# Row pitch of the split activation tiles in SBUF and the buffer count of the diagonal scratch tile

A Trainium2 kernel in Tile, reviewed for correctness before it was run.

## The reference

~~~python
import math
import jax, jax.numpy as jnp
from jax import lax
import numpy as np
D_MODEL = 1024
BATCH = 1
SEQ = 512
DEPTH = 2
RET_HEADS = 4
RET_DK = 128
RET_DV = 128
RET_CHUNK = 128
RET_THETA = 10000.0
DIL_HEADS = 8
DIL_DH = 64
DIL_PATTERNS = ((128, 1), (512, 4), (2048, 16))
DIL_BLOCK = 128
ROPE_THETA = 500000.0
ROT_DIM = DIL_DH // 4
GLA_HEADS = 4
GLA_DK = (D_MODEL // 2) // GLA_HEADS
GLA_DV = D_MODEL // GLA_HEADS
GLA_LOWRANK = 16
GLA_TAU = 16.0
GLA_CHUNK = 64
FFN_HIDDEN = 2816
EPS = 1e-6
EVEN_SIZES = (RET_HEADS * RET_DK, RET_HEADS * RET_DK, RET_HEADS * RET_DV, RET_HEADS * RET_DV,
              DIL_HEADS * DIL_DH, DIL_HEADS * DIL_DH, DIL_HEADS * DIL_DH)
EVEN_IN = sum(EVEN_SIZES)
EVEN_MIX = RET_HEADS * RET_DV + DIL_HEADS * DIL_DH
GLA_SIZES = (GLA_HEADS * GLA_DK, GLA_HEADS * GLA_DK, GLA_HEADS * GLA_DV, GLA_HEADS * GLA_DV, GLA_LOWRANK)
GLA_IN = sum(GLA_SIZES)
GLA_MIX = GLA_HEADS * GLA_DV
kernel_name = "hybrid_retention_dilated_gla_macaron"
def _split(p, sizes):
    out, start = [], 0
    for s in sizes:
        out.append(p[..., start:start + s])
        start += s
    return out
def _rmsnorm(x, g):
    xf = x.astype(jnp.float32)
    y = xf * lax.rsqrt(jnp.mean(xf * xf, axis=-1, keepdims=True) + EPS)
    return (y * g.astype(jnp.float32)).astype(x.dtype)
def _head_norm(o):
    mu = jnp.mean(o, axis=-1, keepdims=True)
    var = jnp.mean(jnp.square(o - mu), axis=-1, keepdims=True)
    return (o - mu) * lax.rsqrt(var + EPS)
def _swiglu(h, wg, wu, wd):
    return (jax.nn.silu(h @ wg) * (h @ wu)) @ wd
def _rotary(x, inv_freq):
    rot = 2 * inv_freq.shape[0]
    pos = jnp.arange(x.shape[1], dtype=jnp.float32)
    ang = pos[:, None] * inv_freq[None, :]
    cos = jnp.cos(ang)[None, :, None, :].astype(x.dtype)
    sin = jnp.sin(ang)[None, :, None, :].astype(x.dtype)
    x1 = x[..., :rot // 2]
    x2 = x[..., rot // 2:rot]
    return jnp.concatenate([x1 * cos - x2 * sin, x2 * cos + x1 * sin, x[..., rot:]], axis=-1)
def _retention(q, k, v):
    B, S, H, Dk = q.shape
    Dv = v.shape[-1]
    C = RET_CHUNK
    N = S // C
    log_g = jnp.log(1.0 - 2.0 ** (-5.0 - jnp.arange(H, dtype=jnp.float32)))
    to_chunks = lambda t: t.reshape(B, N, C, H, t.shape[-1]).transpose(0, 3, 1, 2, 4)
    qc, kc, vc = to_chunks(q), to_chunks(k), to_chunks(v)
    i = jnp.arange(C, dtype=jnp.float32)
    rel = i[:, None] - i[None, :]
    dmask = jnp.where(rel >= 0, jnp.exp(log_g[:, None, None] * jnp.maximum(rel, 0.0)), 0.0)
    scores = jnp.einsum('bhnid,bhnjd->bhnij', qc, kc) * dmask[None, :, None]
    inner = jnp.einsum('bhnij,bhnje->bhnie', scores, vc)
    k_dec = kc * jnp.exp(log_g[:, None] * (C - 1 - i))[None, :, None, :, None]
    kv = jnp.einsum('bhnjd,bhnje->nbhde', k_dec, vc)
    chunk_decay = jnp.exp(log_g * C)[None, :, None, None]
    def step(s, kv_n):
        return s * chunk_decay + kv_n, s
    _, s_prev = lax.scan(step, jnp.zeros((B, H, Dk, Dv), jnp.float32), kv)
    q_dec = qc * jnp.exp(log_g[:, None] * (i + 1.0))[None, :, None, :, None]
    cross = jnp.einsum('bhnid,nbhde->bhnie', q_dec, s_prev)
    o = inner + cross
    return o.transpose(0, 2, 3, 1, 4).reshape(B, S, H, Dv)
def _dilated_branch(q, k, v, window, dil):
    B, S, H, Dh = q.shape
    L = S // dil
    W = window // dil
    c = DIL_BLOCK
    nb = -(-L // c)
    Lp = nb * c
    def split(t):
        return t.reshape(B, L, dil, H, Dh).transpose(0, 2, 3, 1, 4).reshape(B * dil, H, L, Dh)
    qs = jnp.pad(split(q), ((0, 0), (0, 0), (0, Lp - L), (0, 0))).reshape(B * dil, H, nb, c, Dh)
    def kblocks(t):
        t = jnp.pad(split(t), ((0, 0), (0, 0), (c, Lp - L), (0, 0))).reshape(B * dil, H, nb + 1, c, Dh)
        return jnp.concatenate([t[:, :, :-1], t[:, :, 1:]], axis=3)
    kb, vb = kblocks(k), kblocks(v)
    s = jnp.einsum('zhnqd,zhnkd->zhnqk', qs, kb).astype(jnp.float32) * (Dh ** -0.5)
    qi = jnp.arange(c)[:, None]
    kj = jnp.arange(2 * c)[None, :]
    dist = qi + c - kj
    blk = jnp.arange(nb)[:, None, None]
    valid = (dist >= 0) & (dist <= W) & (blk * c + kj - c >= 0)
    s = jnp.where(valid, s, -jnp.inf)
    m = jnp.max(s, axis=-1, keepdims=True)
    p = jnp.exp(s - m)
    l = jnp.sum(p, axis=-1, keepdims=True)
    o = jnp.einsum('zhnqk,zhnkd->zhnqd', p, vb.astype(jnp.float32)) / l
    lse = (m + jnp.log(l))[..., 0]
    o = o.reshape(B, dil, H, Lp, Dh)[:, :, :, :L].transpose(0, 3, 1, 2, 4).reshape(B, S, H, Dh)
    lse = lse.reshape(B, dil, H, Lp)[..., :L].transpose(0, 3, 1, 2).reshape(B, S, H)
    return o, lse
def _dilated_attention(q, k, v):
    outs, lses = [], []
    for window, dil in DIL_PATTERNS:
        o, lse = _dilated_branch(q, k, v, window, dil)
        outs.append(o)
        lses.append(lse)
    w = jax.nn.softmax(jnp.stack(lses, axis=0), axis=0)
    return jnp.sum(w[..., None] * jnp.stack(outs, axis=0), axis=0)
def _retention_dilated_mixer(h, w_in, w_out):
    B, S, _ = h.shape
    rq, rk, rv, rg, dq, dk, dv = _split(h @ w_in, EVEN_SIZES)
    ret_freq = RET_THETA ** (-jnp.linspace(0.0, 1.0, RET_DK // 2, dtype=jnp.float32))
    rq = _rotary(rq.reshape(B, S, RET_HEADS, RET_DK), ret_freq).astype(jnp.float32)
    rk = _rotary(rk.reshape(B, S, RET_HEADS, RET_DK), ret_freq).astype(jnp.float32) * (RET_DK ** -0.5)
    rv = rv.reshape(B, S, RET_HEADS, RET_DV).astype(jnp.float32)
    o_r = _head_norm(_retention(rq, rk, rv)).reshape(B, S, RET_HEADS * RET_DV)
    o_r = o_r * jax.nn.silu(rg.astype(jnp.float32))
    rope_freq = ROPE_THETA ** (-jnp.arange(0, ROT_DIM, 2, dtype=jnp.float32) / ROT_DIM)
    dq = _rotary(dq.reshape(B, S, DIL_HEADS, DIL_DH), rope_freq)
    dk = _rotary(dk.reshape(B, S, DIL_HEADS, DIL_DH), rope_freq)
    dv = dv.reshape(B, S, DIL_HEADS, DIL_DH)
    o_d = _dilated_attention(dq, dk, dv).reshape(B, S, DIL_HEADS * DIL_DH)
    cat = jnp.concatenate([o_r.astype(h.dtype), o_d.astype(h.dtype)], axis=-1)
    return cat @ w_out
def _gla(q, k, v, log_a):
    B, S, H, Dk = q.shape
    Dv = v.shape[-1]
    C = GLA_CHUNK
    N = S // C
    to_chunks = lambda t: t.reshape(B, N, C, H, t.shape[-1]).transpose(0, 3, 1, 2, 4)
    qc, kc, vc, lac = to_chunks(q), to_chunks(k), to_chunks(v), to_chunks(log_a)
    b = jnp.cumsum(lac, axis=3)
    b_last = b[:, :, :, -1:]
    q_t = qc * jnp.exp(b)
    k_t = kc * jnp.exp(-b)
    causal = jnp.tril(jnp.ones((C, C), dtype=bool))
    scores = jnp.where(causal, jnp.einsum('bhnid,bhnjd->bhnij', q_t, k_t), 0.0)
    inner = jnp.einsum('bhnij,bhnje->bhnie', scores, vc)
    kv = jnp.einsum('bhnjd,bhnje->nbhde', kc * jnp.exp(b_last - b), vc)
    decay = jnp.exp(b_last[:, :, :, 0]).transpose(2, 0, 1, 3)
    def step(s, inp):
        kv_n, d_n = inp
        return s * d_n[..., None] + kv_n, s
    _, s_prev = lax.scan(step, jnp.zeros((B, H, Dk, Dv), jnp.float32), (kv, decay))
    cross = jnp.einsum('bhnid,nbhde->bhnie', q_t, s_prev)
    o = inner + cross
    return o.transpose(0, 2, 3, 1, 4).reshape(B, S, H, Dv)
def _gla_mixer(h, w_in, w_a2, b_a, w_out):
    B, S, _ = h.shape
    q, k, v, r, a_low = _split(h @ w_in, GLA_SIZES)
    log_a = jax.nn.log_sigmoid((a_low @ w_a2 + b_a).astype(jnp.float32)) / GLA_TAU
    q = q.reshape(B, S, GLA_HEADS, GLA_DK).astype(jnp.float32) * (GLA_DK ** -0.5)
    k = k.reshape(B, S, GLA_HEADS, GLA_DK).astype(jnp.float32)
    v = v.reshape(B, S, GLA_HEADS, GLA_DV).astype(jnp.float32)
    log_a = log_a.reshape(B, S, GLA_HEADS, GLA_DK)
    o = _head_norm(_gla(q, k, v, log_a)).reshape(B, S, GLA_MIX)
    o = o * jax.nn.silu(r.astype(jnp.float32))
    return o.astype(h.dtype) @ w_out
def setup_inputs(seed: int = 0) -> dict:
    key = jax.random.key(seed)
    ks = jax.random.split(key, 24)
    n_even = (DEPTH + 1) // 2
    n_odd = DEPTH // 2
    f32 = jnp.float32
    def w(k, shape, fan_in):
        return jax.random.normal(k, shape, f32) * (fan_in ** -0.5)
    def gain(k, shape):
        return 1.0 + 0.05 * jax.random.normal(k, shape, f32)
    return {
        "x": jax.random.normal(ks[0], (BATCH, SEQ, D_MODEL), f32),
        "ffn_pre_norm": gain(ks[1], (DEPTH, D_MODEL)),
        "ffn_pre_w_gate": w(ks[2], (DEPTH, D_MODEL, FFN_HIDDEN), D_MODEL),
        "ffn_pre_w_up": w(ks[3], (DEPTH, D_MODEL, FFN_HIDDEN), D_MODEL),
        "ffn_pre_w_down": w(ks[4], (DEPTH, FFN_HIDDEN, D_MODEL), FFN_HIDDEN),
        "mix_norm": gain(ks[5], (DEPTH, D_MODEL)),
        "ab_w_in": w(ks[6], (n_even, D_MODEL, EVEN_IN), D_MODEL),
        "ab_w_out": w(ks[7], (n_even, EVEN_MIX, D_MODEL), EVEN_MIX),
        "gla_w_in": w(ks[8], (n_odd, D_MODEL, GLA_IN), D_MODEL),
        "gla_w_a2": w(ks[9], (n_odd, GLA_LOWRANK, GLA_HEADS * GLA_DK), GLA_LOWRANK),
        "gla_b_a": 0.1 * jax.random.normal(ks[10], (n_odd, GLA_HEADS * GLA_DK), f32),
        "gla_w_out": w(ks[11], (n_odd, GLA_MIX, D_MODEL), GLA_MIX),
        "ffn_post_norm": gain(ks[12], (DEPTH, D_MODEL)),
        "ffn_post_w_gate": w(ks[13], (DEPTH, D_MODEL, FFN_HIDDEN), D_MODEL),
        "ffn_post_w_up": w(ks[14], (DEPTH, D_MODEL, FFN_HIDDEN), D_MODEL),
        "ffn_post_w_down": w(ks[15], (DEPTH, FFN_HIDDEN, D_MODEL), FFN_HIDDEN),
        "final_norm": gain(ks[16], (D_MODEL,)),
    }
def reference(x, ffn_pre_norm, ffn_pre_w_gate, ffn_pre_w_up, ffn_pre_w_down, mix_norm,
              ab_w_in, ab_w_out, gla_w_in, gla_w_a2, gla_b_a, gla_w_out,
              ffn_post_norm, ffn_post_w_gate, ffn_post_w_up, ffn_post_w_down, final_norm):
    for l in range(DEPTH):
        h = _rmsnorm(x, ffn_pre_norm[l])
        x = x + 0.5 * _swiglu(h, ffn_pre_w_gate[l], ffn_pre_w_up[l], ffn_pre_w_down[l])
        h = _rmsnorm(x, mix_norm[l])
        if l % 2 == 0:
            x = x + _retention_dilated_mixer(h, ab_w_in[l // 2], ab_w_out[l // 2])
        else:
            x = x + _gla_mixer(h, gla_w_in[l // 2], gla_w_a2[l // 2], gla_b_a[l // 2], gla_w_out[l // 2])
        h = _rmsnorm(x, ffn_post_norm[l])
        x = x + 0.5 * _swiglu(h, ffn_post_w_gate[l], ffn_post_w_up[l], ffn_post_w_down[l])
    return _rmsnorm(x, final_norm)
_drawn_inputs = setup_inputs
def setup_inputs(seed=0):
    import zlib
    import numpy as np
    out = dict(_drawn_inputs(seed))
    spreads = {}
    factors = {'gla_b_a': 2.693}
    for name, (base, spread) in spreads.items():
        noise = np.random.default_rng([zlib.crc32(name.encode()), seed]).standard_normal(out[name].shape)
        drawn = base * np.exp(spread * noise) if base else spread * noise
        out[name] = __import__('jax').numpy.asarray(drawn.astype(out[name].dtype))
    for name, factor in factors.items():
        out[name] = (out[name] * factor).astype(out[name].dtype)
    return out
~~~

## The kernel before

This version passed the check below.

~~~python
import math
from contextlib import ExitStack, contextmanager
import numpy as np
import concourse.bacc as bacc
import concourse.bass as bass
import concourse.tile as tile
from concourse import mybir
from concourse._compat import with_exitstack
from concourse.bass_utils import run_bass_kernel_spmd
F32 = mybir.dt.float32
F32R = mybir.dt.float32r
AF = mybir.ActivationFunctionType
ALU = mybir.AluOpType
AX = mybir.AxisListType
PSUM = bass.MemoryType.PSUM
P = 128
T = 512
NT = T // P
D = 1024
KD = D // P
FF = 2816
KF = FF // P
EPS = 1e-6
WC = 1024
LOOK = 3
HELD = 4
PASS3 = 0.65
DOWN_SPLIT = ((0, 8), (8, 15), (15, 22))
RET_HEADS, RET_DK = 4, 128
DIL_HEADS, DIL_DH = 8, 64
GLA_HEADS, GLA_DK, GLA_DV = 4, 128, 256
GLA_LOW = 16
GLA_TAU = 16.0
BIG = 1.0e30
def split2(x):
    return x.rearrange("p (a b) -> p a b", b=P)
class Trunk:
    def __init__(self, ctx, tc, a):
        self.tc, self.nc, self.a = tc, tc.nc, a
        pool = lambda name, **kw: ctx.enter_context(tc.tile_pool(name=name, **kw))
        self.const = pool("const", bufs=1)
        self.keep = pool("keep", bufs=1)
        self.xg = pool("xg", bufs=KD)
        self.wpool = pool("wpool", bufs=4)
        self.misc = pool("misc", bufs=1)
        self.n = 0
        self.plan, self.ready, self.pending = [], [], []
    def uid(self, s):
        self.n += 1
        return f"{s}_{self.n}"
    @contextmanager
    def banks(self, **tags):
        with self.tc.tile_pool(name=self.uid("ps"), bufs=1, space=PSUM, reuse_waits="tile") as self.ps:
            self.tags = tags
            yield
    def psum(self, tag):
        return self.ps.tile([P, T], F32, tag=tag, name=self.uid(tag), bufs=self.tags[tag])
    def t2k(self, pool, tag, dtype=F32, bufs=None, shape=None):
        kw = {} if bufs is None else {"bufs": bufs}
        return pool.tile(shape or [P, T], dtype, tag=tag, name=self.uid(tag), **kw)
    def weights(self):
        while self.plan and len(self.ready) <= LOOK:
            self.ready.append(self.load_w(*self.plan.pop(0)))
        return self.ready.pop(0)
    def load_w(self, src, cols):
        nc = self.nc
        raw = self.t2k(self.wpool, "wraw", shape=[P, WC], bufs=2)
        nc.sync.dma_start(out=raw[:, :cols], in_=src)
        hi = self.t2k(self.wpool, "whi", F32R, shape=[P, WC])
        lo = self.t2k(self.wpool, "wlo", F32R, shape=[P, WC])
        self.halved = nc.scalar.copy(out=hi[:, :cols], in_=raw[:, :cols]).ins
        nc.vector.tensor_tensor(out=lo[:, :cols], in0=raw[:, :cols], in1=hi[:, :cols].bitcast(F32), op=ALU.subtract)
        return hi, lo
    def hook(self):
        if self.pending:
            with self.tc.issue_after(self.last):
                self.pending.pop(0)()
    def fill(self, filler, us):
        while us > 0:
            t = next(filler, None)
            if t is None:
                return
            us -= t
    def weave(self, main, filler):
        for us in main:
            self.fill(filler, us)
    def halves(self, pool, tag, src, bufs):
        nc = self.nc
        hi = self.t2k(pool, tag + "h", F32R, bufs)
        lo = self.t2k(pool, tag + "l", F32R, bufs)
        nc.scalar.copy(out=hi, in_=src)
        nc.vector.tensor_tensor(out=lo, in0=src, in1=hi.bitcast(F32), op=ALU.subtract)
        return hi, lo
    def mm3(self, out, w, x, first, last):
        mm = self.nc.tensor.matmul
        mm(out, lhsT=w[0], rhs=x[0], start=first, stop=False)
        mm(out, lhsT=w[0], rhs=x[1], start=False, stop=False)
        self.last = mm(out, lhsT=w[1], rhs=x[0], start=False, stop=last).ins
    def setup(self):
        nc, a = self.nc, self.a
        self.ones = self.const.tile([P, P], F32, name="ones")
        nc.vector.memset(self.ones, 1.0)
        self.ones_r = self.const.tile([P, P], F32R, name="ones_r")
        nc.vector.tensor_copy(out=self.ones_r, in_=self.ones)
        self.mhalf = self.const.tile([P, 8], F32, name="mhalf")
        nc.vector.memset(self.mhalf, -0.5)
        nc.scalar.copy(out=self.t2k(self.misc, "warm", shape=[P, 8]), in_=self.mhalf)
        self.gain = self.const.tile([P, 7 * KD], F32, name="gain")
        nc.scalar.dma_start(out=self.gain, in_=a["gains"])
        self.ident = self.const.tile([P, P], F32, name="ident")
        nc.scalar.dma_start(out=self.ident, in_=a["ident"])
        self.x = [self.keep.tile([P, T], F32, name=f"x{k}", tag=f"x{k}") for k in range(KD)]
        self.h = []
        for k in range(KD):
            nc.sync.dma_start(out=self.x[k], in_=a["x"][:, k, :])
            self.scaled(k, 0)
            if k == 0:
                self.ready.append(self.load_w(*self.plan.pop(0)))
        for _ in range(2):
            self.ready.append(self.load_w(*self.plan.pop(0)))
        with self.tc.tile_pool(name="start", bufs=1, reuse_waits="tile") as pool:
            parts = []
            with self.tc.issue_after(self.halved):
                for k in range(KD):
                    sq = self.t2k(pool, f"sq{k}")
                    nc.scalar.activation(out=sq, in_=self.x[k], func=AF.Square)
                    if k % (KD // 2) == 0:
                        parts.append(sq)
                    else:
                        (nc.vector if k < KD // 2 else nc.gpsimd).tensor_tensor(out=parts[-1], in0=parts[-1], in1=sq, op=ALU.add)
            nc.gpsimd.tensor_tensor(out=parts[0], in0=parts[0], in1=parts[1], op=ALU.add)
        self.pending = [lambda: None, lambda: None, lambda: self.stats_cols(parts[:1]), self.stats_rows]
    def scaled(self, k, idx):
        nc = self.nc
        g = self.gain[:, idx * KD + k: idx * KD + k + 1]
        hi = self.t2k(self.xg, "xgh", F32R)
        lo = self.t2k(self.xg, "xgl", F32R)
        nc.scalar.activation(out=hi, in_=self.x[k], func=AF.Copy, scale=g)
        nc.vector.scalar_tensor_tensor(out=lo, in0=self.x[k], scalar=g, in1=hi.bitcast(F32), op0=ALU.mult, op1=ALU.subtract)
        if k == 0:
            self.h = []
        self.h.append((hi, lo))
    def prep(self, k, idx):
        self.scaled(k, idx)
        self.squares(k)
    def squares(self, k):
        nc = self.nc
        sq = self.t2k(self.misc, "sqa") if k == 0 else self.t2k(self.misc, "sq", bufs=2)
        nc.scalar.activation(out=sq, in_=self.x[k], func=AF.Square)
        if k == 0:
            self.sqacc = sq
            return
        nc.gpsimd.tensor_tensor(out=self.sqacc, in0=self.sqacc, in1=sq, op=ALU.add)
        if k == KD - 1:
            acc = self.sqacc
            self.pending = [lambda: self.stats_cols([acc]), self.stats_rows]
    def rstd_cols(self, cols, parts, n, out, nt=NT):
        nc = self.nc
        for t in range(nt):
            for i, p in enumerate(parts):
                nc.tensor.matmul(cols[:, t:t + 1], lhsT=p[:, t * P:(t + 1) * P], rhs=self.ones[:, 0:1],
                                 start=i == 0, stop=i == len(parts) - 1)
        v = self.t2k(self.misc, "var", bufs=2, shape=[P, NT])
        nc.vector.tensor_scalar(out=v[:, :nt], in0=cols[:, 0:nt], scalar1=1.0 / n, scalar2=EPS, op0=ALU.mult, op1=ALU.add)
        nc.gpsimd.tensor_tensor(out=out[:, :nt], in0=v[:, :nt], in1=self.mhalf[:, 0:nt], op=ALU.pow)
    def rows(self, cols, tag, nt=NT):
        nc = self.nc
        ps = self.psum(tag)
        half = self.t2k(self.misc, "colh", F32R, bufs=2, shape=[P, 2, NT])
        ident = self.ident.unsqueeze(1).broadcast_to([P, nt, P])
        nc.vector.tensor_copy(out=half[:, 0, :nt], in_=cols[:, :nt])
        nc.vector.tensor_tensor(out=half[:, 1, :nt], in0=cols[:, :nt], in1=half[:, 0, :nt].bitcast(F32), op=ALU.subtract)
        for i in range(2):
            diag = self.t2k(self.misc, "diag", F32R, bufs=2)
            nc.vector.tensor_tensor(out=split2(diag[:, :nt * P]), in0=ident, in1=half[:, i, :nt].bitcast(F32).unsqueeze(2).broadcast_to([P, nt, P]),
                                    op=ALU.mult)
            nc.tensor.matmul(ps[:, :nt * P], lhsT=self.ones_r, rhs=diag[:, :nt * P], start=i == 0, stop=i == 1)
        return ps
    def stats_cols(self, parts):
        self.rcol = self.t2k(self.misc, "rcol", bufs=2, shape=[P, NT])
        self.rstd_cols(self.psum("sc"), parts, D, self.rcol)
    def stats_rows(self):
        ps = self.rows(self.rcol, "sc")
        self.rrow = self.t2k(self.misc, "rrow", bufs=2)
        self.nc.scalar.copy(out=self.rrow, in_=ps)
    def proj_steps(self, done):
        w = self.weights()
        ps = self.psum("pj")
        for k in range(KD):
            s = slice(k * P, (k + 1) * P)
            self.mm3(ps, (w[0][:, s], w[1][:, s]), self.h[k], k == 0, k == KD - 1)
            if k < KD - 1:
                yield PASS3
        done(ps)
        yield PASS3
    def proj_t(self):
        out = []
        for _ in self.proj_steps(out.append):
            pass
        self.hook()
        return out[0]
    def proj_n_steps(self, tags, done):
        ps = [self.psum(t) for t in tags]
        per = WC // T
        for c in range(KD // per):
            w = self.weights()
            for t in range(NT):
                ts = slice(t * P, (t + 1) * P)
                for i in range(per):
                    k = c * per + i
                    s = slice(i * T, (i + 1) * T)
                    hi, lo = self.h[k]
                    self.mm3(ps[t], (hi[:, ts], lo[:, ts]), (w[0][:, s], w[1][:, s]), k == 0, k == KD - 1)
                if c == KD // per - 1:
                    done(t, ps[t])
                yield per * PASS3
    def out_steps(self, order, early, tags, idx):
        nc = self.nc
        first = []
        for d in range(KD):
            w = self.weights()
            ps = self.psum(tags[d % len(tags)])
            first.append((d, w, ps))
            ks = order[:early] if d < HELD else order
            for i, k in enumerate(ks):
                s = slice(k * P, (k + 1) * P)
                self.mm3(ps, (w[0][:, s], w[1][:, s]), self.cat[k], i == 0, i == KD - 1)
                if d < HELD:
                    yield PASS3
            if d < HELD - 1:
                continue
            for e, w, ps in first:
                for i, k in enumerate(order[early:] if e < HELD else []):
                    s = slice(k * P, (k + 1) * P)
                    self.mm3(ps, (w[0][:, s], w[1][:, s]), self.cat[k], False, early + i == KD - 1)
                nc.vector.tensor_tensor(out=self.x[e], in0=ps, in1=self.x[e], op=ALU.add)
                self.scaled(e, idx)
                self.squares(e)
            first = []
    def ffn(self, nxt):
        nc, tc = self.nc, self.tc
        with tc.tile_pool(name=self.uid("ffn"), bufs=KF, reuse_waits="tile") as pool, self.banks(pj=6, sc=2):
            act, held = [], []
            def glu(g, u):
                gs = self.t2k(pool, "gs", bufs=3)
                us = self.t2k(pool, "us", bufs=3)
                nc.vector.tensor_tensor(out=gs, in0=g, in1=self.rrow, op=ALU.mult)
                nc.scalar.activation(out=gs, in_=gs, func=AF.Silu)
                nc.vector.tensor_tensor(out=us, in0=u, in1=self.rrow, op=ALU.mult)
                nc.vector.tensor_tensor(out=us, in0=us, in1=gs, op=ALU.mult)
                act.append(self.halves(pool, "act", us, KF))
            for n in range(KF):
                g = self.proj_t()
                if n > 1:
                    glu(*held.pop(0))
                u = self.proj_t()
                held.append((g, u))
            for gu in held:
                glu(*gu)
            for d in range(KD):
                ws = [self.weights() for _ in DOWN_SPLIT]
                if nxt is None and d == KD - 1:
                    self.pending = []
                    for half in range(2):
                        self.last_half(d, ws, act, slice(half * T // 2, (half + 1) * T // 2))
                    while self.pending:
                        self.hook()
                    break
                ps = self.psum("pj")
                self.down(ps, ws, act, slice(0, T))
                nc.vector.scalar_tensor_tensor(out=self.x[d], in0=ps, scalar=0.5, in1=self.x[d], op0=ALU.mult, op1=ALU.add)
                if nxt is not None:
                    self.scaled(d, nxt)
                self.squares(d)
    def down(self, ps, ws, act, ts):
        for w, (k0, k1) in zip(ws, DOWN_SPLIT):
            for k in range(k0, k1):
                s = slice((k - k0) * P, (k - k0 + 1) * P)
                self.mm3(ps, (w[0][:, s], w[1][:, s]), (act[k][0][:, ts], act[k][1][:, ts]), k == 0, k == KF - 1)
                if k in (5, 12):
                    self.hook()
    def last_half(self, d, ws, act, ts):
        nc = self.nc
        n = ts.stop - ts.start
        ps = self.psum("pj")
        self.down(ps[:, :n], ws, act, ts)
        x = self.x[d][:, ts]
        nc.vector.scalar_tensor_tensor(out=x, in0=ps[:, :n], scalar=0.5, in1=x, op0=ALU.mult, op1=ALU.add)
        self.hook()
        sq = self.t2k(self.misc, "sq", bufs=2)
        nc.scalar.activation(out=sq[:, :n], in_=x, func=AF.Square)
        col = self.t2k(self.misc, "rcol", bufs=2, shape=[P, NT])
        row = []
        def store(k0, k1):
            for k in range(k0, k1):
                x = self.x[k][:, ts]
                g = self.gain[:, 6 * KD + k: 6 * KD + k + 1]
                nc.vector.scalar_tensor_tensor(out=x, in0=x, scalar=g, in1=row[0][:, :n], op0=ALU.mult, op1=ALU.mult)
                (nc.sync if k % 2 else nc.scalar).dma_start(out=self.a["out"][:, k, ts], in_=x)
        def middle():
            row.append(self.rows(col, "sc", n // P))
            store(0, KD // 2)
        acc = self.sqacc[:, ts]
        self.pending = [lambda: self.rstd_cols(self.psum("sc"), [acc, sq], D, col, n // P), middle, lambda: store(KD // 2, KD)]
    def rotate(self, pool, ps, cos, sin, out, shift):
        nc = self.nc
        t = self.t2k(pool, "rot", bufs=2)
        if shift is None:
            hf = P // 2
            nc.vector.tensor_tensor(out=t[:hf], in0=ps[hf:], in1=sin[:hf], op=ALU.mult)
            nc.vector.tensor_tensor(out=t[hf:], in0=ps[:hf], in1=sin[hf:], op=ALU.mult)
        else:
            nc.vector.stream_shuffle(out=t, in_=ps, mask=shift)
            nc.vector.tensor_tensor(out=t, in0=t, in1=sin, op=ALU.mult)
        nc.vector.tensor_tensor(out=out, in0=ps, in1=cos, op=ALU.mult)
        nc.vector.tensor_tensor(out=out, in0=out, in1=t, op=ALU.add)
    def table(self, pool, tag, src, bufs, scaled):
        nc = self.nc
        t = self.t2k(pool, tag, bufs=bufs)
        nc.scalar.dma_start(out=t, in_=src)
        if scaled:
            nc.vector.tensor_tensor(out=t, in0=t, in1=self.rrow, op=ALU.mult)
        return t
    def centered(self, pool, ps, t, width):
        nc = self.nc
        nh = T // width
        v = self.t2k(pool, "v", bufs=self.vbufs)
        nc.scalar.activation(out=v, in_=ps, func=AF.Copy, scale=self.rcol[:, t:t + 1])
        vv = v.rearrange("p (h e) -> p h e", h=nh)
        mu = self.t2k(self.misc, "mu", bufs=2, shape=[P, nh])
        nc.vector.tensor_reduce(out=mu, in_=vv, axis=AX.X, op=ALU.add)
        nc.vector.tensor_scalar(out=mu, in0=mu, scalar1=1.0 / width, scalar2=None, op0=ALU.mult)
        nc.vector.tensor_tensor(out=vv, in0=vv, in1=mu.unsqueeze(2).broadcast_to([P, nh, width]), op=ALU.subtract)
        return v
    def norm_steps(self, pool, outs, gates, cat, sq_tag, sq_bufs):
        nc = self.nc
        sqs = []
        for o in outs:
            s = self.t2k(pool, sq_tag, bufs=sq_bufs)
            nc.scalar.activation(out=s, in_=o, func=AF.Square)
            sqs.append(s)
        for s in sqs[1:]:
            nc.vector.tensor_tensor(out=sqs[0], in0=sqs[0], in1=s, op=ALU.add)
        yield 1.5
        col = self.t2k(self.misc, "hcol", bufs=2, shape=[P, NT])
        self.rstd_cols(self.psum("sc"), sqs[:1], P * len(outs), col)
        yield 5.5
        row = self.rows(col, "sc")
        for o, g, c in zip(outs, gates, cat):
            g = g()
            nc.vector.tensor_tensor(out=g, in0=row, in1=g, op=ALU.mult)
            nc.vector.tensor_tensor(out=g, in0=o, in1=g, op=ALU.mult)
            self.cat[c] = self.halves(pool, "cat", g, KD)
        yield 3.0
    def gate(self, pool, ps):
        nc = self.nc
        g = self.t2k(pool, "gate", bufs=self.gbufs)
        nc.vector.tensor_tensor(out=g, in0=ps, in1=self.rrow, op=ALU.mult)
        nc.scalar.activation(out=g, in_=g, func=AF.Silu)
        return g
    def mixer_even(self, nxt):
        nc, tc, a = self.nc, self.tc, self.a
        self.cat = [None] * KD
        self.vbufs, self.gbufs = 8, 3
        swap = list(range(8, 16)) + list(range(8)) + list(range(16, 32))
        with tc.tile_pool(name="even", bufs=1, reuse_waits="tile") as pool, self.banks(pj=4, sc=2, tp=1, o=1):
            mask = pool.tile([P, 10 * P], F32, name="mask", tag="mask")
            nc.scalar.dma_start(out=mask, in_=a["dil_mask"])
            dqk, rqk, gates, dv, rv = [], [], [], [], []
            tables = {}
            def turned(to, kind, shift):
                def done(ps):
                    t = self.t2k(pool, "qk", bufs=6)
                    self.rotate(pool, ps, *tables[kind], t, shift)
                    to.append(t)
                return done
            def load_tables(kind):
                tables[kind] = [self.table(pool, n, a[f"{kind}_{n}"], 2, True) for n in ("cos", "sin")]
            def dv_done(t, ps):
                vt = self.t2k(pool, "v", bufs=self.vbufs)
                nc.scalar.activation(out=vt, in_=ps, func=AF.Copy, scale=self.rcol[:, t:t + 1])
                dv.append(vt)
            self.used, room = {"qk": 0, "gate": 0}, {"qk": 6, "gate": self.gbufs}
            def space(of, made):
                while len(made) - self.used[of] >= room[of]:
                    yield None
            def filler():
                for _ in range(4):
                    yield from space("qk", dqk)
                    yield from self.proj_steps(turned(dqk, "dil", swap))
                load_tables("ret")
                yield from self.proj_n_steps(["pj"] * NT, lambda t, ps: rv.append(self.centered(pool, ps, t, P)))
                for _ in range(4):
                    yield from space("qk", dqk + rqk)
                    yield from self.proj_steps(turned(rqk, "ret", None))
                for h in range(RET_HEADS):
                    yield from space("gate", gates)
                    yield from self.proj_steps(lambda ps: gates.append(self.gate(pool, ps)))
                    if h < 2:
                        for _ in range(2):
                            yield from space("qk", dqk + rqk)
                            yield from self.proj_steps(turned(rqk, "ret", None))
            more = filler()
            def need(to, n):
                while len(to) < n:
                    assert next(more) is not None
            held = [self.proj_t() for _ in range(3)]
            load_tables("dil")
            for ps in held:
                turned(dqk, "dil", swap)(ps)
            turned(dqk, "dil", swap)(self.proj_t())
            for _ in self.proj_n_steps(["pj"] * NT, dv_done):
                pass
            self.weave(self.dilated(pool, dqk, dv, mask, need), more)
            last = self.retention(pool, rqk, rv, gates, need, more)
            for _ in more:
                pass
            out = self.out_steps([4, 5, 6, 7, 0, 1, 2, 3], KD - 1, ["pj"], nxt)
            self.weave(last, out)
            for _ in out:
                pass
    def dilated(self, pool, qk, v, mask, need):
        nc = self.nc
        items = [(pair, half, t) for pair in range(DIL_HEADS // 2) for half in range(2) for t in range(NT)]
        live, after = {}, []
        def scores(pair, half, t):
            need(qk, 2 * pair + 2)
            q, k = qk[2 * pair:2 * pair + 2]
            r = slice(half * DIL_DH, (half + 1) * DIL_DH)
            n = (t + 1) * P
            if t == 0:
                live[pair, half] = self.t2k(self.misc, "st", bufs=3, shape=[P, 2, NT])
                if half == 0:
                    live[pair] = self.t2k(pool, "on", bufs=2)
            st = live[pair, half]
            sc = self.psum("sc")
            nc.tensor.matmul(sc[:, :n], lhsT=q[r, t * P:n], rhs=k[r, :n], start=True, stop=True)
            p = self.t2k(pool, "p", bufs=3)
            off = t * (t + 1) // 2 * P
            m, l = st[:, 0, t:t + 1], st[:, 1, t:t + 1]
            nc.vector.tensor_tensor_reduce(out=p[:, :n], in0=sc[:, :n], in1=mask[:, off:off + n], scale=-(DIL_DH ** -0.5),
                                           scalar=3.0e38, op0=ALU.add, op1=ALU.min, accum_out=m)
            nc.scalar.activation(out=p[:, :n], in_=p[:, :n], func=AF.Exp, scale=-1.0, bias=m, accum_out=l)
            live[pair, half, t] = p
            if half and t == NT - 1:
                self.used["qk"] += 2
        def turn(pair, half, t):
            n = (t + 1) * P
            p = live.pop((pair, half, t))
            tp = self.psum("tp")
            for j in range(t + 1):
                nc.tensor.transpose(out=tp[:, j * P:(j + 1) * P], in_=p[:, j * P:(j + 1) * P], identity=self.ident)
            pt = self.t2k(pool, "pt", bufs=3)
            nc.scalar.copy(out=pt[:, :n], in_=tp[:, :n])
            live[pair, half, t] = pt
        def values(pair, half, t):
            h = 2 * pair + half
            pt = live.pop((pair, half, t))
            if t == 0:
                live["o"] = self.psum("o")[:, :NT * DIL_DH].rearrange("p (t e) -> p t e", t=NT)
            o = live["o"]
            for j in range(t + 1):
                nc.tensor.matmul(o[:, t, :], lhsT=pt[:, j * P:(j + 1) * P], rhs=v[j][:, h * DIL_DH:(h + 1) * DIL_DH],
                                 start=j == 0, stop=j == t)
            if t < NT - 1:
                return
            st = live.pop((pair, half))
            on = live[pair]
            nc.vector.reciprocal(out=st[:, 1, :], in_=st[:, 1, :])
            nc.vector.tensor_tensor(out=on.rearrange("p (t a e) -> p t a e", t=NT, a=2)[:, :, half, :], in0=o,
                                    in1=st[:, 1, :].unsqueeze(2).broadcast_to([P, NT, DIL_DH]), op=ALU.mult)
            if half:
                after.append(pair)
        def join(pair):
            on = live.pop(pair)
            tp = self.psum("tp")
            for t in range(NT):
                s = slice(t * P, (t + 1) * P)
                nc.tensor.transpose(out=tp[:, s], in_=on[:, s], identity=self.ident)
            self.cat[RET_HEADS + pair] = self.halves(pool, "cat", tp, KD)
        for i in range(len(items) + 3):
            if i < len(items):
                scores(*items[i])
                yield 0.6
            if 0 <= i - 1 < len(items):
                turn(*items[i - 1])
                yield 0.6
            if after:
                join(after.pop())
            if 0 <= i - 2 < len(items):
                values(*items[i - 2])
                yield 0.6
    def retention(self, pool, qk, v, gates, need, more):
        nc = self.nc
        def head(h, o):
            dec = self.table(pool, "dec", self.a["ret_decay"][h], 2, False)
            need(qk, 2 * h + 2)
            q, k = qk[2 * h:2 * h + 2]
            held = None
            for j in range(NT + 1):
                now = held
                if j < NT:
                    n = T - j * P
                    sc = self.psum("sc")
                    nc.tensor.matmul(sc[:, :n], lhsT=k[:, j * P:(j + 1) * P], rhs=q[:, j * P:], start=True, stop=True)
                    s = self.t2k(pool, "p", bufs=3)
                    nc.vector.tensor_tensor(out=s[:, :n], in0=sc[:, :n], in1=dec[:, :n], op=ALU.mult)
                    held = j, n, s
                    if j == NT - 1:
                        self.used["qk"] += 2
                    yield 1.3
                if now:
                    i, n, s = now
                    nc.tensor.matmul(o[:, i * P:], lhsT=v[i][:, h * P:(h + 1) * P], rhs=s[:, :n], start=i == 0, stop=i == NT - 1)
                    yield 0.7
        def gate(h):
            need(gates, h + 1)
            self.used["gate"] += 1
            return gates[h]
        norm = iter(())
        for h in range(RET_HEADS):
            o = self.psum("o" if h % 2 == 0 else "tp")
            for us in head(h, o):
                self.fill(more, us)
                self.fill(more, next(norm, 0.0))
            self.weave(norm, more)
            norm = self.norm_steps(pool, [o], [lambda h=h: gate(h)], [h], "pt", 3)
        return norm
    def mixer_odd(self, nxt):
        nc, tc, a = self.nc, self.tc, self.a
        self.cat = [None] * KD
        self.vbufs, self.gbufs = 8, 6
        with tc.tile_pool(name="odd", bufs=1, reuse_waits="tile") as pool, self.banks(pj=3, sc=3, o=2):
            cum = pool.tile([P, P], F32, name="cum", tag="cum")
            nc.scalar.dma_start(out=cum, in_=a["gla_cum"])
            tri = pool.tile([P, T], F32, name="tri", tag="tri")
            nc.scalar.dma_start(out=tri, in_=a["gla_tri"])
            wa = pool.tile([GLA_LOW + 1, T], F32, name="wa", tag="wa")
            nc.scalar.dma_start(out=wa, in_=a["w_a2"])
            low = pool.tile([GLA_LOW + 1, T], F32, name="low", tag="low")
            nc.vector.memset(low, 1.0)
            v, gates, qk, ex2 = [[], []], [], [], []
            ps = self.proj_t()
            held = [self.proj_t(), self.proj_t()]
            nc.vector.tensor_tensor(out=low[:GLA_LOW], in0=ps[:GLA_LOW], in1=self.rrow[:GLA_LOW], op=ALU.mult)
            logs = pool.tile([P, NT, T], F32, name="la", tag="la")
            la = [logs[:, t, :] for t in range(NT)]
            zs = [self.psum(t) for t in ("sc", "sc", "sc", "o")]
            for t in range(NT):
                nc.tensor.matmul(zs[t], lhsT=low[:, t * P:(t + 1) * P], rhs=wa, start=True, stop=True)
                nc.scalar.activation(out=la[t], in_=zs[t], func=AF.Abs)
            gates += [self.gate(pool, ps) for ps in held]
            nc.scalar.activation(out=logs, in_=logs, func=AF.Exp, scale=-1.0)
            nc.scalar.activation(out=logs, in_=logs, func=AF.Ln, bias=1.0)
            def v_steps(half):
                return self.proj_n_steps(["pj", "pj", "pj", "o"], lambda t, ps: v[half].append(self.centered(pool, ps, t, GLA_DV)))
            def cums(h):
                b = self.psum("sc")
                for c in range(NT):
                    nc.tensor.matmul(b[:, c * P:(c + 1) * P], lhsT=la[c][:, h * P:(h + 1) * P], rhs=cum, start=True, stop=True)
                e1 = self.t2k(pool, "e1", bufs=2)
                e2 = self.t2k(pool, "e2", bufs=2)
                nc.scalar.activation(out=e1, in_=b, func=AF.Exp)
                nc.scalar.activation(out=e2, in_=b, func=AF.Exp, scale=-1.0)
                mid, end = slice(P // 2 - 1, T, P), slice(P - 1, T, P)
                nc.vector.tensor_copy(out=ex[:, h, 0, :], in_=e1[:, mid])
                nc.vector.tensor_copy(out=ex[:, h, 1, :], in_=e1[:, end])
                nc.vector.tensor_tensor(out=ex[:, h, 2, :], in0=ex[:, h, 0, :], in1=ex[:, h, 1, :], op=ALU.mult)
                nc.vector.memset(e1[:, mid], 1.0)
                nc.vector.memset(e2[:, mid], 1.0)
                nc.vector.scalar_tensor_tensor(out=e1, in0=e1, scalar=GLA_DK ** -0.5, in1=self.rrow, op0=ALU.mult, op1=ALU.mult)
                nc.vector.tensor_tensor(out=e2, in0=e2, in1=self.rrow, op=ALU.mult)
                ex2.append((e1, e2))
            def apply(h, i):
                def done(ps):
                    e = ex2[h][i]
                    nc.vector.tensor_tensor(out=e, in0=ps, in1=e, op=ALU.mult)
                    qk.append(e)
                return done
            for _ in v_steps(0):
                pass
            for t in range(NT):
                nc.vector.scalar_tensor_tensor(out=la[t], in0=zs[t], scalar=0.0, in1=la[t], op0=ALU.min, op1=ALU.subtract)
            ex = pool.tile([P, GLA_HEADS, 3, NT], F32, name="ex", tag="ex")
            more = v_steps(1)
            self.fill(more, 3.0)
            cums(0)
            for _ in more:
                pass
            for i in range(2):
                for _ in self.proj_steps(apply(0, i)):
                    pass
            def filler(h):
                cums(h)
                for i in range(2):
                    yield from self.proj_steps(apply(h, i))
                for i in range(2):
                    yield from self.proj_steps(lambda ps: gates.append(self.gate(pool, ps)))
            out = self.out_steps(list(range(KD)), KD - 2, ["pj", "pj", "pj", "sc"], nxt)
            for h in range(GLA_HEADS):
                more = filler(h + 1) if h < GLA_HEADS - 1 else out
                vh = [x[:, (h % 2) * GLA_DV:(h % 2 + 1) * GLA_DV] for x in v[h // 2]]
                self.weave(self.gla(pool, h, qk[2 * h], qk[2 * h + 1], vh, ex[:, h], tri, gates), more)
                for _ in more:
                    pass
    def gla(self, pool, h, q, k, v, ex, tri, gates):
        nc = self.nc
        hf = P // 2
        sc = self.psum("sc")
        kt = self.psum("sc")
        sl = [slice(c * P, (c + 1) * P) for c in range(NT)]
        for c in range(NT):
            if c < NT - 1:
                nc.tensor.transpose(out=kt[:, sl[c]], in_=k[:, sl[c]], identity=self.ident)
        for c in range(NT):
            nc.tensor.matmul(sc[:, sl[c]], lhsT=k[:, sl[c]], rhs=q[:, sl[c]], start=True, stop=True)
        st = self.t2k(pool, "st", bufs=2)
        s3, c3, t3 = split2(st), split2(sc), split2(tri)
        nc.gpsimd.memset(s3[hf:, :, :hf], 0.0)
        kn = self.t2k(pool, "kn", bufs=2)
        nc.scalar.copy(out=kn[:, :T - P], in_=kt[:, :T - P])
        nc.vector.tensor_tensor(out=st[:hf], in0=sc[:hf], in1=tri[:hf], op=ALU.mult)
        nc.vector.tensor_tensor(out=s3[hf:, :, hf:], in0=c3[hf:, :, hf:], in1=t3[hf:, :, hf:], op=ALU.mult)
        yield 1.9
        outs = [self.psum("o"), self.psum("o")]
        state = None
        for c in range(NT):
            if c < NT - 1:
                kv = self.psum("sc")
                nc.tensor.matmul(kv[:, :GLA_DV], lhsT=kn[:, sl[c]], rhs=v[c], start=True, stop=True)
                new = self.t2k(pool, "state", bufs=2, shape=[P, GLA_DV])
                nc.vector.tensor_scalar(out=new, in0=kv[:, :GLA_DV], scalar1=ex[:, 1, c:c + 1], scalar2=None, op0=ALU.mult)
                if c:
                    nc.vector.scalar_tensor_tensor(out=new, in0=state, scalar=ex[:, 2, c:c + 1], in1=new, op0=ALU.mult, op1=ALU.add)
                state = new
                sp = self.t2k(pool, "sp", bufs=2, shape=[P, GLA_DV])
                nc.vector.tensor_scalar(out=sp, in0=state, scalar1=ex[:, 0, c + 1:c + 2], scalar2=None, op0=ALU.mult)
            if c:
                for i, o in enumerate(outs):
                    e = slice(i * P, (i + 1) * P)
                    nc.tensor.matmul(o[:, sl[c]], lhsT=before[:, e], rhs=q[:, sl[c]], start=False, stop=True)
            if c < NT - 1:
                before = sp
                for i, o in enumerate(outs):
                    e = slice(i * P, (i + 1) * P)
                    if c == 0:
                        nc.tensor.matmul(o[:, sl[0]], lhsT=v[0][:, e], rhs=st[:, sl[0]], start=True, stop=True)
                    nc.tensor.matmul(o[:, sl[c + 1]], lhsT=v[c + 1][:, e], rhs=st[:, sl[c + 1]], start=True, stop=False)
                yield 1.3
        yield from self.norm_steps(pool, outs, [lambda i=i: gates[2 * h + i] for i in range(2)], [2 * h, 2 * h + 1], "osq", 2)
    def run(self):
        a = self.a
        tiles = lambda w: [(w[i], WC) for i in range(w.shape[0])]
        def ffn(f):
            for n in range(KF):
                self.plan.extend((a["w_gu"][f, n, i], WC) for i in range(2))
            for d in range(KD):
                self.plan.extend((a[f"w_down{c}"][f, d], (k1 - k0) * P) for c, (k0, k1) in enumerate(DOWN_SPLIT))
        ffn(0)
        qk = lambda n, j, m: [(a[n][j], WC), (a[n][j + m], WC)]
        self.plan += qk("w_dqk", 0, 4) + qk("w_dqk", 1, 4) + tiles(a["w_dv"]) + qk("w_dqk", 2, 4) + qk("w_dqk", 3, 4)
        self.plan += tiles(a["w_rv"]) + qk("w_rqk", 0, 4) + qk("w_rqk", 1, 4)
        for h in range(RET_HEADS):
            self.plan += [(a["w_rg"][h], WC)] + (qk("w_rqk", h + 2, 4) if h < 2 else [])
        self.plan += tiles(a["w_eo"])
        ffn(1)
        ffn(2)
        self.plan += [(a["w_low"], WC)] + tiles(a["w_gr"])[:2] + tiles(a["w_gv"][0]) + tiles(a["w_gv"][1]) + qk("w_gqk", 0, 4)
        for h in range(1, GLA_HEADS):
            self.plan += qk("w_gqk", h, 4) + tiles(a["w_gr"])[2 * h:2 * h + 2]
        self.plan += tiles(a["w_go"])
        ffn(3)
        self.setup()
        self.ffn(1)
        self.mixer_even(2)
        self.ffn(3)
        self.ffn(4)
        self.mixer_odd(5)
        self.ffn(None)
@with_exitstack
def trunk_kernel(ctx: ExitStack, tc: tile.TileContext, a):
    Trunk(ctx, tc, a).run()
def constants():
    f32 = np.float32
    pos = np.arange(T, dtype=f32)
    def angles(freq):
        ang = (pos[None, :] * freq.astype(f32)[:, None]).astype(f32).astype(np.float64)
        return np.cos(ang), np.sin(ang)
    lin = np.linspace(0.0, 1.0, RET_DK // 2, dtype=f32).astype(np.float64)
    c, s = angles(10000.0 ** -lin)
    ret_cos, ret_sin = np.concatenate([c, c]), np.concatenate([-s, s])
    rot = DIL_DH // 4
    ex = (np.arange(0, rot, 2, dtype=f32) / rot).astype(np.float64)
    c, s = angles(500000.0 ** -ex)
    dil_cos, dil_sin = np.ones((P, T)), np.zeros((P, T))
    for r in (0, DIL_DH):
        dil_cos[r:r + rot] = np.concatenate([c, c])
        dil_sin[r:r + rot] = np.concatenate([-s, s])
    i = np.arange(T)
    rel = i[None, :] - np.arange(P)[:, None]
    g = np.log(1.0 - 2.0 ** (-5.0 - np.arange(RET_HEADS)))
    decay = np.where(rel >= 0, np.exp(g[:, None, None] * np.maximum(rel, 0)), 0.0) * RET_DK ** -0.5
    dist = i[:, None] - i[None, :]
    count = (dist >= 0) * ((dist <= 128) * 1 + (dist % 4 == 0) * 1 + (dist % 16 == 0) * 1)
    mask = np.where(count > 0, DIL_DH ** 0.5 * np.log(np.maximum(count, 1)), -BIG)
    mask = np.concatenate([mask[t * P:(t + 1) * P, :(t + 1) * P] for t in range(NT)], axis=1)
    j = np.arange(P)
    cum = (j[:, None] <= j[None, :]) * 1.0 - (j[:, None] < P // 2)
    cum[:, P // 2 - 1] = j < P // 2
    tri = np.tile(j[:, None] <= j[None, :], (1, NT))
    out = dict(ident=np.eye(P), ret_cos=ret_cos, ret_sin=ret_sin, dil_cos=dil_cos, dil_sin=dil_sin, ret_decay=decay,
               dil_mask=mask, gla_cum=cum / GLA_TAU, gla_tri=tri)
    return {n: np.ascontiguousarray(v, dtype=f32) for n, v in out.items()}
def layout(x, ffn_pre_norm, ffn_pre_w_gate, ffn_pre_w_up, ffn_pre_w_down, mix_norm, ab_w_in, ab_w_out, gla_w_in, gla_w_a2,
           gla_b_a, gla_w_out, ffn_post_norm, ffn_post_w_gate, ffn_post_w_up, ffn_post_w_down, final_norm):
    def tiles(w):
        k, n = w.shape
        return w.reshape(k // P, P, n // P, P).transpose(2, 1, 0, 3).reshape(n // P, P, k)
    def wide(w):
        return w.reshape(KD // 2, 2, P, T).transpose(0, 2, 1, 3).reshape(KD // 2, P, 2 * T)
    out = constants()
    out["x"] = x[0].T.reshape(KD, P, T).transpose(1, 0, 2)
    norms = [ffn_pre_norm[0], mix_norm[0], ffn_post_norm[0], ffn_pre_norm[1], mix_norm[1], ffn_post_norm[1], final_norm]
    out["gains"] = np.stack(norms).reshape(7, KD, P).transpose(2, 0, 1).reshape(P, 7 * KD)
    ffns = [(w[0][l], w[1][l], w[2][l]) for l in range(2) for w in ((ffn_pre_w_gate, ffn_pre_w_up, ffn_pre_w_down),
                                                                  (ffn_post_w_gate, ffn_post_w_up, ffn_post_w_down))]
    out["w_gu"] = np.stack([np.stack([tiles(g), tiles(u)], axis=1) for g, u, _ in ffns])
    for c, (k0, k1) in enumerate(DOWN_SPLIT):
        out[f"w_down{c}"] = np.stack([tiles(d[k0 * P:k1 * P]) for _, _, d in ffns])
    w = ab_w_in[0]
    out["w_rqk"], out["w_rg"] = tiles(w[:, :1024]), tiles(w[:, 1536:2048])
    out["w_dqk"] = tiles(w[:, 2048:3072])
    out["w_rv"], out["w_dv"] = wide(w[:, 1024:1536]), wide(w[:, 3072:3584])
    out["w_eo"] = tiles(ab_w_out[0])
    w = gla_w_in[0]
    out["w_gqk"], out["w_gr"] = tiles(w[:, :1024]), tiles(w[:, 2048:3072])
    out["w_gv"] = np.stack([wide(w[:, 1024:1536]), wide(w[:, 1536:2048])])
    low = np.zeros((D, P), np.float32)
    low[:, :GLA_LOW] = w[:, 3072:]
    out["w_low"] = tiles(low)[0]
    out["w_a2"] = np.concatenate([gla_w_a2[0], gla_b_a[0][None]], axis=0)
    out["w_go"] = tiles(gla_w_out[0])
    return {n: np.ascontiguousarray(v) for n, v in out.items()}
def kernel(**inputs):
    arrays = layout(**{n: np.asarray(v) for n, v in inputs.items()})
    nc = bacc.Bacc("TRN2", target_bir_lowering=False, num_devices=1)
    a, feeds = {}, {}
    for name, v in arrays.items():
        feeds[f"in_{name}"] = v
        a[name] = nc.dram_tensor(f"in_{name}", v.shape, mybir.dt.from_np(v.dtype), kind="ExternalInput").ap()
    a["out"] = nc.dram_tensor("out", (P, KD, T), F32, kind="ExternalOutput").ap()
    with tile.TileContext(nc) as tc:
        trunk_kernel(tc, a)
    r = run_bass_kernel_spmd(nc, [feeds], core_ids=[0])
    y = r.results[0]["out"]
    return np.ascontiguousarray(y.transpose(1, 0, 2).reshape(D, T).T)[None]
~~~

## The change

The float32r halves of the normalised activations (`xgh`, `xgl`) and of the FFN activations (`acth`, `actl`) get a few spare elements at the end of each row. Consecutive slots then no longer sit at an exact 2 KiB pitch, and every user still sees a `[P, T]` view through `[:, :T]`. The spare bytes are paid for by keeping one `diag` scratch tile instead of two in `rows`. The arithmetic, the matmul order and the weight plan stay as they were.

~~~diff
--- before.py
+++ after.py
@@ -24,8 +24,9 @@
 WC = 1024
 LOOK = 3
 HELD = 4
 PASS3 = 0.65
+XG_STEP, ACT_STEP = 16, 8
 DOWN_SPLIT = ((0, 8), (8, 15), (15, 22))
 RET_HEADS, RET_DK = 4, 128
 DIL_HEADS, DIL_DH = 8, 64
 GLA_HEADS, GLA_DK, GLA_DV = 4, 128, 256
@@ -83,12 +84,12 @@
             us -= t
     def weave(self, main, filler):
         for us in main:
             self.fill(filler, us)
-    def halves(self, pool, tag, src, bufs):
-        nc = self.nc
-        hi = self.t2k(pool, tag + "h", F32R, bufs)
-        lo = self.t2k(pool, tag + "l", F32R, bufs)
+    def halves(self, pool, tag, src, bufs, step=0):
+        nc = self.nc
+        hi = self.t2k(pool, tag + "h", F32R, bufs, shape=[P, T + step])[:, :T]
+        lo = self.t2k(pool, tag + "l", F32R, bufs, shape=[P, T + step])[:, :T]
         nc.scalar.copy(out=hi, in_=src)
         nc.vector.tensor_tensor(out=lo, in0=src, in1=hi.bitcast(F32), op=ALU.subtract)
         return hi, lo
     def mm3(self, out, w, x, first, last):
@@ -132,10 +133,10 @@
         self.pending = [lambda: None, lambda: None, lambda: self.stats_cols(parts[:1]), self.stats_rows]
     def scaled(self, k, idx):
         nc = self.nc
         g = self.gain[:, idx * KD + k: idx * KD + k + 1]
-        hi = self.t2k(self.xg, "xgh", F32R)
-        lo = self.t2k(self.xg, "xgl", F32R)
+        hi = self.t2k(self.xg, "xgh", F32R, shape=[P, T + XG_STEP])[:, :T]
+        lo = self.t2k(self.xg, "xgl", F32R, shape=[P, T + XG_STEP])[:, :T]
         nc.scalar.activation(out=hi, in_=self.x[k], func=AF.Copy, scale=g)
         nc.vector.scalar_tensor_tensor(out=lo, in0=self.x[k], scalar=g, in1=hi.bitcast(F32), op0=ALU.mult, op1=ALU.subtract)
         if k == 0:
             self.h = []
@@ -170,9 +171,9 @@
         ident = self.ident.unsqueeze(1).broadcast_to([P, nt, P])
         nc.vector.tensor_copy(out=half[:, 0, :nt], in_=cols[:, :nt])
         nc.vector.tensor_tensor(out=half[:, 1, :nt], in0=cols[:, :nt], in1=half[:, 0, :nt].bitcast(F32), op=ALU.subtract)
         for i in range(2):
-            diag = self.t2k(self.misc, "diag", F32R, bufs=2)
+            diag = self.t2k(self.misc, "diag", F32R, bufs=1)
             nc.vector.tensor_tensor(out=split2(diag[:, :nt * P]), in0=ident, in1=half[:, i, :nt].bitcast(F32).unsqueeze(2).broadcast_to([P, nt, P]),
                                     op=ALU.mult)
             nc.tensor.matmul(ps[:, :nt * P], lhsT=self.ones_r, rhs=diag[:, :nt * P], start=i == 0, stop=i == 1)
         return ps
@@ -247,9 +248,9 @@
                 nc.vector.tensor_tensor(out=gs, in0=g, in1=self.rrow, op=ALU.mult)
                 nc.scalar.activation(out=gs, in_=gs, func=AF.Silu)
                 nc.vector.tensor_tensor(out=us, in0=u, in1=self.rrow, op=ALU.mult)
                 nc.vector.tensor_tensor(out=us, in0=us, in1=gs, op=ALU.mult)
-                act.append(self.halves(pool, "act", us, KF))
+                act.append(self.halves(pool, "act", us, KF, ACT_STEP))
             for n in range(KF):
                 g = self.proj_t()
                 if n > 1:
                     glu(*held.pop(0))
~~~

## The check

The check is the build for the chip, then a run in the instruction-level simulator with its race detector on. The run must end, and the outputs must be finite and agree with the reference within bounds. The ways it can end:

A. it passes
B. a data race: two accesses to the same memory (SBUF, PSUM or DRAM) that nothing orders, a PSUM bank conflict among them
C. a semaphore race: a wait that different increments can meet, or an increment or clear that is not ordered with a wait and can change what the wait sees
D. deadlock or hang: instructions wait on each other for ever, whether the build finds the cycle, the simulator stops, or the run times out
E. NaN or inf turns up in an output or on the way
F. wrong values: finite, but they differ from the reference by more than the check allows
G. a read of memory that was never written or still holds another tile's data, or an access out of bounds
H. the build refuses the kernel: no space, an operand or instruction that the hardware rules do not allow, or a check of the builder such as low-precision accumulation
I. the chip stops the program with an error

## The review, before the run

**SBUF space** is the first risk, because tiles grow. Bytes per partition, with small tiles rounded up to 32:

- `const` is 1792 and `keep` is 16384.
- `wpool` is 40960: two `wraw`, four `whi` and four `wlo` of 4096 each.
- `xg` was 32768 and is now 16 × 2112 = 33792.
- `misc` was 14784 and is 12736 with one `diag`.
- The standing total goes from 106688 to 105664.

The phase pools add to that:

- The even pool is 105472: mask 5120, cos/sin 8192, rot 4096, qk 12288, v 16384, gate 6144, p 6144, pt 6144, on 4096, cat 32768, dec 4096. The total was 212160 and is now 211136.
- The ffn pool was 102400 and is now 44 × 2080 + 12288 = 103808. The total is 209472.
- The odd pool is about 101056, for a total near 206720.

The Trainium skill's SBUF page gives about 208 KiB usable on trn2, which is 212992. Every phase fits. The new maximum is also below the 212160 that the earlier version already built with. Two `diag` slots would have brought the even phase to 213184, over the limit, which explains the cut. The pitches 2112 and 2080 are multiples of 32, so no hidden padding appears.

**`diag` with one slot** deserves the least trust. In `rows`, trip 0 writes `diag` on VectorE and `lhsT=self.ones_r, rhs=diag[:, :nt * P]` reads it on TensorE. Trip 1's VectorE write must then wait for that matmul.

- Tile orders this reuse through the slot's release, so there is no write-after-read race.
- The only readers of the first `diag` precede the second's first write in code, so the release never depends on the later tile.
- `issue_after(self.last)` ties the stats matmuls to a matmul traced earlier, so it closes no cycle.
- The next call's first `diag` waits for the previous call's second matmul, again earlier in code.
- The cost is a short stall. The open PSUM group owns its `sc` bank, so other matmuls running between its two parts cannot clear its written-bits.

**Slot counts elsewhere.** `xgh`/`xgl` keep 8 slots and `acth`/`actl` keep 22. Each has as many tiles live as before.

**Reuse across pools.** New `act` slots straddle tiles of the previous phase's pool, since 2080 does not divide into 2048. The passing version already had such partial overlaps: the 5120-byte mask put the even pool's tiles off the ffn pool's 2 KiB grid. `reuse_waits="tile"` covered them.

`parts[:1]` is read after the `start` pool has closed. That read is traced in the third projection's hook, before the first `glu` writes any ffn tile. The order is unchanged by the new pitch.

**Views.** `hi` and `lo` are now slices rather than tiles.

- `.bitcast(F32)` on a slice is already used in `load_w`.
- Slicing a slice, as in `hi[:, ts]` and `act[k][0][:, ts]`, is already done with `acc = self.sqacc[:, ts]` and `p[:, t * P:(t + 1) * P]`.
- Keeping only a view of a tile is already done with `live["o"]`.
- `cat` calls `halves` with `step=0`, giving shape `[P, T]` as before.
- The argument order in `t2k(pool, tag, dtype, bufs, shape=...)` matches its signature.

**Uninitialised reads.** The pad columns are never written. No consumer reaches past `T`: matmul operands use `:T`, a 128-column slice or a half. The subtraction in `halves` reads only the view. In `last_half`, `rows` with two blocks writes and reads only `diag[:, :nt * P]`.

**Operand rules.** Starts stay 4-byte aligned, the inner step stays 1 and the matmul output stays 512 columns. Partition starts are unchanged.

**Numerics.** The same values go through the same instructions in the same accumulation order. No PSUM tag or bank count changes, and no semaphore is written by hand.

Chances: A 94%, B 1%, C 0.5%, D 1.5%, E 0.3%, F 0.5%, G 0.7%, H 1.3%, I 0.2%.

Forecast: A

## The result

The version passed the check. It also gave the right result on a Trainium2 chip.

## Which parts matter

Each of these was run through the same check:

- the change without its part at lines 174 to 174 (from `diag = self.t2k(self.misc, "diag", F32R, bufs=2)`) of the kernel before: was refused by the build ("ValueError: Not enough space for pool "even" with 103 kb per partition, max_allocated=0 in MemoryType.SB. There was 102.65625 kb per partition left /   Pool allocated at kernel.py:367 /   line 754, in kernel: trunk_kernel(tc, a)")

## Why

**Space decides whether it builds.** The run with two `diag` slots was refused: pool "even" needed 103 kb and 102.65625 kb was left. 103 kb is 105472 bytes, which is the review's sum for the even pool. What was left is 105120 bytes, so that form was 352 bytes short.

The change takes both sides from there. `shape=[P, T + XG_STEP]` adds 64 bytes to each of 16 slots, which is 1024 bytes in a pool that stays open for the whole kernel. The line `diag = self.t2k(self.misc, "diag", F32R, bufs=1)` gives back 2048 bytes.

With that line 107168 bytes are left for the even pool, so it fits with 1696 to spare. By the same arithmetic the earlier version had 672 bytes to spare, less than the 1024 added. The cut to one `diag`, or another saving of at least 352 bytes, is therefore a condition of the build.

The `ACT_STEP` padding is in the ffn pool, 103808 bytes by count. That pool is opened before the even one and is not the pool that the message names.

**One `diag` slot is still ordered.** In `rows`, trip 0 writes `diag` on VectorE and the matmul with `rhs=diag[:, :nt * P]` reads it. Trip 1's tile takes the same slot at its first write, after the release of trip 0's tile. That release depends only on accesses earlier in code: trip 0's multiply and matmul.

Place the two in code order: the holder (trip 0's matmul) comes before the waiter (trip 1's multiply). The waiter waits for the holder and the holder needs nothing from the waiter, so no cycle forms. Writing both `diag` tiles first and only then issuing both matmuls would make the second write wait for a matmul later in code, so this argument from code order would no longer serve. It would be a cycle only if that matmul in turn needed the second tile, which trip 0's matmul does not. That form was not run.

**Accumulation over the stall.** The group `start=i == 0, stop=i == 1` can stay open longer in its `sc` bank, because trip 1's multiply waits for trip 0's matmul. By the Trainium skill's PSUM page, a starting matmul clears written-bits only in the bank that it targets. The `sc` tile holds its whole bank until it is released, so matmuls into other tiles cannot disturb the sum.

**The padding is never read.** Every padded tile is cut with `[:, :T]` where it is made, before any instruction uses it. The writers, `nc.scalar.copy(out=hi, in_=src)` and the subtraction in `halves`, the activation and the `scalar_tensor_tensor` in `scaled`, cover exactly those 512 columns, and the readers take the view or slices of it. Leaving out the cut in `scaled` would have set 528 output columns against the 512 input columns of its activation. In `halves` for `act` it would have set 520 output columns against 512 input columns. Neither was run.

**Slot counts and values.** `xgh` and `xgl` keep 8 slots, and `acth` and `actl` keep `KF`. `cat` calls `halves` with the default `step=0`, so its tiles are unchanged. No operand value, dtype or accumulation order changes.

**What the evidence does not settle.** No timing is shown, so whether the new pitch or the single `diag` slot helps or costs time is open. `XG_STEP` and `ACT_STEP` were not tried one at a time. The message plus the counted standing pools (107712 bytes) gives a limit of 212832 bytes, 160 below 208 KiB. Whether a reservation or a miscount explains that is not shown.

## On a chip

The version also gave the right result on a Trainium2 chip, so the question of values is closed for that run. What stays open is speed: neither the pass nor the chip result shown includes a time, and nothing shown says what the row pitch or the single `diag` slot does to it.

## The review in hindsight

The forecast was right, and the step that decided it was the byte count of each phase. The review put the even pool at 105472 bytes, which is the 103 kb in the build's message. It also said that "Two `diag` slots would have brought the even phase to 213184, over the limit", and the run with two slots was refused at that pool.

One figure was loose. The review took 212992 bytes as the limit, so its overshoot was 192 bytes where the build's was 352. By its own standing sum, the real room was 160 bytes smaller. The verdict did not hang on this, since the new total of 211136 is below the 212160 that had already built. That comparison was the sound one.

The `diag` argument was also to the point: it named the reader of the first tile and showed that it comes before the second tile's first write in code. No run singled out that ordering, but the pass with the race detector on agrees with it.

## What to carry to other kernels

When a change pads tiles, multiply the padding by the slot count and add it to the total of the pools open at the same time, then compare with the tightest phase. Here 64 bytes in each of 16 slots was more than the room left, and the build refused the kernel until another tile gave up a slot. A total below one that has already built is safer ground than a nominal capacity figure. When a tag drops to one slot, check that every reader of the old tile comes in code before the first write of the next.
